# Re-homing the head transposes and the last head's attention map among PSUM banks 4, 5 and 6

A Trainium2 kernel in raw Bass, reviewed for correctness before it was run.

## The reference

~~~python
import math
import jax, jax.numpy as jnp
from jax import lax
import numpy as np
D_MODEL = 2048
BATCH = 1
SEQ = 256
DEPTH = 2
CHUNK = 64
Q_BLOCK = 128
D_DIFF = D_MODEL // 2
DIFF_HEAD_DIM = 128
DIFF_QK_HALF = DIFF_HEAD_DIM // 2
N_DIFF_HEADS = D_DIFF // DIFF_HEAD_DIM
DIFF_SCALE = 1.0 / math.sqrt(DIFF_QK_HALF)
D_POOL = D_MODEL // 4
POOL_WINDOWS = (2, 4, 8, 16)
N_POOL_GROUPS = len(POOL_WINDOWS)
POOL_GROUP = D_POOL // N_POOL_GROUPS
CONV_CH = D_MODEL // 4
CONV_K = 31
D_IN = 3 * D_DIFF + D_POOL + 2 * CONV_CH
D_MIX = D_DIFF + D_POOL + CONV_CH
D_FF = ((8 * D_MODEL // 3 + 127) // 128) * 128
FFN_CONV_K = 3
RMS_EPS = 1e-6
LN_EPS = 1e-5
kernel_name = "hybrid_diffattn_pool_conformer_convffn"
def rmsnorm(x, g):
    xf = x.astype(jnp.float32)
    y = xf * lax.rsqrt(jnp.mean(xf * xf, axis=-1, keepdims=True) + RMS_EPS)
    return (y * g.astype(jnp.float32)).astype(x.dtype)
def layernorm(x, g, b):
    xf = x.astype(jnp.float32)
    mu = jnp.mean(xf, axis=-1, keepdims=True)
    var = jnp.mean(jnp.square(xf - mu), axis=-1, keepdims=True)
    y = (xf - mu) * lax.rsqrt(var + LN_EPS)
    return (y * g.astype(jnp.float32) + b.astype(jnp.float32)).astype(x.dtype)
def causal_dwconv(x, w, b):
    k = w.shape[0]
    y = lax.conv_general_dilated(
        x, w[:, None, :].astype(x.dtype), window_strides=(1,), padding=[(k - 1, 0)],
        dimension_numbers=("NWC", "WIO", "NWC"), feature_group_count=x.shape[-1])
    return y + b.astype(x.dtype)
def multiscale_pool(u, w_pool, pool_scale):
    bsz, s, _ = u.shape
    ug = u.reshape(bsz, s, N_POOL_GROUPS, POOL_GROUP)
    c = jnp.cumsum(ug.astype(jnp.float32), axis=1)
    t = jnp.arange(s)
    means = []
    for g, w in enumerate(POOL_WINDOWS):
        cg = c[:, :, g]
        lag = jnp.pad(cg, ((0, 0), (w, 0), (0, 0)))[:, :s]
        cnt = jnp.minimum(t + 1, w).astype(jnp.float32)[None, :, None]
        means.append((cg - lag) / cnt)
    pooled = jnp.stack(means, axis=2).astype(u.dtype) - ug
    y = jnp.einsum("bsgc,gcd->bsgd", pooled, w_pool)
    return y.reshape(bsz, s, D_POOL) * pool_scale
def diff_attention(q, k, v, lam, lam_init, head_gain):
    bsz, s, h, _ = q.shape
    nb = s // Q_BLOCK
    slopes = jnp.exp2(-8.0 * (jnp.arange(h, dtype=jnp.float32) + 1.0) / h)
    kpos = jnp.arange(s)
    k1, k2 = k[..., :DIFF_QK_HALF], k[..., DIFF_QK_HALF:]
    qb = q.reshape(bsz, nb, Q_BLOCK, h, 2 * DIFF_QK_HALF).transpose(1, 0, 2, 3, 4)
    def block(args):
        qblk, i = args
        tpos = i * Q_BLOCK + jnp.arange(Q_BLOCK)
        allowed = (kpos // CHUNK)[None, :] <= (tpos // CHUNK)[:, None]
        dist = jnp.abs(tpos[:, None] - kpos[None, :]).astype(jnp.float32)
        bias = jnp.where(allowed[None], -slopes[:, None, None] * dist[None], -jnp.inf)
        def probs(qh, kh):
            sc = jnp.einsum("bqhd,bkhd->bhqk", qh, kh).astype(jnp.float32) * DIFF_SCALE + bias
            return jax.nn.softmax(sc, axis=-1)
        a = probs(qblk[..., :DIFF_QK_HALF], k1) - lam * probs(qblk[..., DIFF_QK_HALF:], k2)
        return jnp.einsum("bhqk,bkhd->bqhd", a.astype(v.dtype), v)
    o = lax.map(block, (qb, jnp.arange(nb)))
    o = o.transpose(1, 0, 2, 3, 4).reshape(bsz, s, h, DIFF_HEAD_DIM)
    of = o.astype(jnp.float32)
    of = of * lax.rsqrt(jnp.mean(of * of, axis=-1, keepdims=True) + RMS_EPS)
    of = of * head_gain.astype(jnp.float32) * (1.0 - lam_init)
    return of.astype(v.dtype).reshape(bsz, s, h * DIFF_HEAD_DIM)
def conformer_conv(c_in, dw_w, dw_b, ln_g, ln_b, pw_w, pw_b):
    a = c_in[..., :CONV_CH] * jax.nn.sigmoid(c_in[..., CONV_CH:])
    a = causal_dwconv(a, dw_w, dw_b)
    a = jax.nn.silu(layernorm(a, ln_g, ln_b))
    return a @ pw_w + pw_b
def setup_inputs(seed: int = 0) -> dict:
    key = jax.random.key(seed)
    ks = jax.random.split(key, 24)
    f32 = jnp.float32
    nrm = lambda k, shape, scale: jax.random.normal(k, shape, f32) * scale
    L = DEPTH
    return {
        "x": jax.random.normal(ks[0], (BATCH, SEQ, D_MODEL), f32),
        "norm_mix": 1.0 + nrm(ks[1], (L, D_MODEL), 0.05),
        "w_in": nrm(ks[2], (L, D_MODEL, D_IN), D_MODEL ** -0.5),
        "lam_q1": nrm(ks[3], (L, DIFF_QK_HALF), 0.1),
        "lam_k1": nrm(ks[4], (L, DIFF_QK_HALF), 0.1),
        "lam_q2": nrm(ks[5], (L, DIFF_QK_HALF), 0.1),
        "lam_k2": nrm(ks[6], (L, DIFF_QK_HALF), 0.1),
        "diff_head_gain": 1.0 + nrm(ks[7], (L, N_DIFF_HEADS, DIFF_HEAD_DIM), 0.05),
        "pool_w": nrm(ks[8], (L, N_POOL_GROUPS, POOL_GROUP, POOL_GROUP), POOL_GROUP ** -0.5),
        "pool_scale": 1.0 + nrm(ks[9], (L, D_POOL), 0.1),
        "conv_dw_w": nrm(ks[10], (L, CONV_K, CONV_CH), CONV_K ** -0.5),
        "conv_dw_b": nrm(ks[11], (L, CONV_CH), 0.02),
        "conv_ln_g": 1.0 + nrm(ks[12], (L, CONV_CH), 0.05),
        "conv_ln_b": nrm(ks[13], (L, CONV_CH), 0.02),
        "conv_pw_w": nrm(ks[14], (L, CONV_CH, CONV_CH), CONV_CH ** -0.5),
        "conv_pw_b": nrm(ks[15], (L, CONV_CH), 0.02),
        "w_out": nrm(ks[16], (L, D_MIX, D_MODEL), D_MIX ** -0.5),
        "norm_ffn": 1.0 + nrm(ks[17], (L, D_MODEL), 0.05),
        "w_ffn_in": nrm(ks[18], (L, D_MODEL, 2 * D_FF), D_MODEL ** -0.5),
        "ffn_conv_w": nrm(ks[19], (L, FFN_CONV_K, D_FF), FFN_CONV_K ** -0.5),
        "ffn_conv_b": nrm(ks[20], (L, D_FF), 0.02),
        "w_ffn_out": nrm(ks[21], (L, D_FF, D_MODEL), D_FF ** -0.5),
        "final_norm": 1.0 + nrm(ks[22], (D_MODEL,), 0.05),
    }
def reference(x, norm_mix, w_in, lam_q1, lam_k1, lam_q2, lam_k2, diff_head_gain,
              pool_w, pool_scale, conv_dw_w, conv_dw_b, conv_ln_g, conv_ln_b,
              conv_pw_w, conv_pw_b, w_out, norm_ffn, w_ffn_in, ffn_conv_w,
              ffn_conv_b, w_ffn_out, final_norm):
    bsz, s, _ = x.shape
    o_k = D_DIFF
    o_v = 2 * D_DIFF
    o_a = 3 * D_DIFF
    o_c = 3 * D_DIFF + D_POOL
    for l in range(DEPTH):
        h = rmsnorm(x, norm_mix[l])
        p = h @ w_in[l]
        q = p[..., :o_k].reshape(bsz, s, N_DIFF_HEADS, DIFF_HEAD_DIM)
        k = p[..., o_k:o_v].reshape(bsz, s, N_DIFF_HEADS, DIFF_HEAD_DIM)
        v = p[..., o_v:o_a].reshape(bsz, s, N_DIFF_HEADS, DIFF_HEAD_DIM)
        a_in = p[..., o_a:o_c]
        c_in = p[..., o_c:]
        lam_init = 0.8 - 0.6 * math.exp(-0.3 * l)
        lam = (jnp.exp(jnp.sum(lam_q1[l].astype(jnp.float32) * lam_k1[l].astype(jnp.float32)))
               - jnp.exp(jnp.sum(lam_q2[l].astype(jnp.float32) * lam_k2[l].astype(jnp.float32)))
               + lam_init)
        y_b = diff_attention(q, k, v, lam, lam_init, diff_head_gain[l])
        y_a = multiscale_pool(a_in, pool_w[l], pool_scale[l])
        y_c = conformer_conv(c_in, conv_dw_w[l], conv_dw_b[l], conv_ln_g[l],
                             conv_ln_b[l], conv_pw_w[l], conv_pw_b[l])
        x = x + jnp.concatenate([y_b, y_a, y_c], axis=-1) @ w_out[l]
        h = rmsnorm(x, norm_ffn[l])
        gu = h @ w_ffn_in[l]
        g = causal_dwconv(gu[..., :D_FF], ffn_conv_w[l], ffn_conv_b[l])
        x = x + (jax.nn.silu(g) * gu[..., D_FF:]) @ w_ffn_out[l]
    return rmsnorm(x, final_norm)
_drawn_inputs = setup_inputs
def setup_inputs(seed=0):
    import zlib
    import numpy as np
    out = dict(_drawn_inputs(seed))
    spreads = {}
    factors = {'conv_dw_b': 3.396, 'conv_ln_b': 7.193, 'conv_pw_b': 4.502, 'ffn_conv_b': 4.652}
    for name, (base, spread) in spreads.items():
        noise = np.random.default_rng([zlib.crc32(name.encode()), seed]).standard_normal(out[name].shape)
        drawn = base * np.exp(spread * noise) if base else spread * noise
        out[name] = __import__('jax').numpy.asarray(drawn.astype(out[name].dtype))
    for name, factor in factors.items():
        out[name] = (out[name] * factor).astype(out[name].dtype)
    return out
~~~

## The kernel before

This version passed the check below.

Parts that the change does not touch are left out, as marked.

~~~python
import math
LAYERS = 2
DM = 2048
S = 256
P = 128
KC = DM // P
NH = 8
HALF = 64
CHUNK = 64
FF = 5504
FC = FF // P
POOL_WINDOWS = (2, 4, 8, 16)
CONV_K = 31
PAD = CONV_K - 1
NT = 4
RING = 4
PB = 8
PIECE = PB * P
A_COLS = (3584, 4096, 2048, 0, 1024, 512, 1536, 2560, 3072)
CV, CG, V0, Q0, K0, Q1, K1, V1, PO = range(9)
A_TILES = (4, 4, 2, 4, 4, 4, 4, 2, 4)
A_BANKS = ((0, 1, 2, 3), (5, 6, 7, 0), (4, 5), (1, 2, 3, 0), (4, 5, 6, 7), (1, 2, 3, 0), (1, 2, 3, 0), (2, 3), (0, 1, 2, 3))
B_CHUNKS = (0, 1, 12, 13, 2, 3, 14, 15, 8, 9, 10, 11, 4, 5, 6, 7)
CJ = FC // NT
CR = FC - CJ * NT
DP = (FC + 1) // 2
# ... lines 27 to 29 left out
CT = C0 + CJ * 16
D0 = CT + 12
PIECES = D0 + 4 * DP
assert PIECES % RING == 0
TA = [sum(A_TILES[:g]) for g in range(9)]
TB = sum(A_TILES)
TC = TB + 16
TT = TC + CJ * 8
TD = TT + 2 * NT
TILES = TD + 16
CREDIT = 8
DONE0, SLOT0 = 1, 1
LO0 = 1
P_NF, P_NN, P_HG, P_PS, P_DW = 0, 16, 32, 40, 44
P_DB = P_DW + 4 * CONV_K
P_LG, P_LB, P_PB = P_DB + 4, P_DB + 8, P_DB + 12
P_FF = P_DB + 16
P_LI = P_FF + 4 * FC
NPAR = P_LI + 2
P_LAM = NPAR
K_ND, K_ID, K_ON, K_IC = 0, 256, 384, 512
NCON = K_IC + 4 * 16
HEAD_SCALE = {g: tuple(2.0 ** (h + i + 1) for i in range(4)) for g, h in ((Q0, 0), (Q1, 4))}
SCORE_AT = (41, 44, 47, 50, 57, 60, 62, 65)
VALUES_AT = (47, 50, 53, 56, 64, 66, 68, 71)
LN_AT = 61
TAPS_AT = dict(zip(range(19, 60), (4, 4, 3, 4, 4, 3, 4, 4, 3, 4, 4, 3, 4, 3, 0, 2, 4, 4, 3, 4, 4, 3, 0, 3, 3, 2, 4, 3, 1, 3,
                                   0, 0, 2, 3, 0, 4, 4, 3, 0, 4, 6)))
assert sum(TAPS_AT.values()) == (CONV_K - 1) * NT
WARM = 6
COLS = NT * P
FRONT = 3 * COLS
STORES = ((1, 0), (0, 0), (1, 1), (1, 2), (0, 1), (0, 2), (1, 3), (0, 3))
FIRST_X = 4
X_PARTS = ((0, 2), (2, 2), (4, 2), (6, 2), (8, 4), (12, 4))
# ... lines 65 to 72 left out
ENDS = dict(group_ends())
SLOT_INCS = PIECES - len(ENDS)
# ... lines 75 to 78 left out
STEPS = {"dve": 235, "loop": 5, "pool": 5}
SEEN = {}
def program(nc, xT, wstream, params, lamv, consts, poolw, pww, gain_rows, outT):
# ... lines 82 to 85 left out
    ALU, ACT, AX = mybir.AluOpType, mybir.ActivationFunctionType, mybir.AxisListType
    ctx = ExitStack()
    with ctx:
        def sb(name, shape, dt=f32, where=ctx):
            return where.enter_context(nc.sbuf_tensor(name, shape, dt))
        def sem(name):
            return ctx.enter_context(nc.semaphore(name))
# ... lines 93 to 120 left out
        with ExitStack() as mixers:
# ... lines 122 to 127 left out
            poolw_sb = sb("poolw_sb", [P, 4, P], f32, mixers)
            E = sb("E", [P, 2, 2, 3 * P], f32, mixers)
            att = sb("att", [P, 2, 3 * P], f32, mixers)
            attT = sb("attT", [P, 3 * P], f32, mixers)
            junk = sb("junk", [P, 2, P], f32, mixers)
            win0 = sb("win0", [P, 2, PAD + S], f32, mixers)
            mx = sb("mx", [P, NH, 4], f32, mixers)
            sm = sb("sm", [P, NH, 4], f32, mixers)
            rs = sb("rs", [P, NH, 4], f32, mixers)
            ratio = sb("ratio", [P, NH, 2], f32, mixers)
            hs = sb("hs", [P, NH, 2], f32, mixers)
            hr = sb("hr", [P, NH, 2], f32, mixers)
        hidden0 = sb("hidden0", [P, FC, 2 * S], f32r, until_last_ffn)
        until_last_ffn.close()
        hidden1 = sb("hidden1", [P, FC, 2 * S], f32r)
        hidden_of = (hidden0, hidden1)
        ps = [ctx.enter_context(nc.psum_tensor(f"bank{b}", [P, 512], f32)) for b in range(8)]
        S0, S1, AT = ps[4], ps[5], ps[6]
        OUT = AT[:, 0:S]
        MISC = ps[7][:, 0:S]
        PWISE = (ps[7][:, 0:S], ps[7][:, S:2 * S])
        POOLED = [ps[4][:, 0:S], ps[5][:, 0:S], MISC, ps[6][:, 0:S]]
        HEADS = POOLED
        lam_all = E[:, 0].rearrange("p m k -> p (m k)")
        lam_in, lam_prod = lam_all[:, 0:256], lam_all[:, 256:384]
        quarter_of = [y[:], gt[:, :, 0:S], qT[:, 0:4, :], kT[:, 0:4, :]]
        dist, ident, ones = con[:, K_ND:K_ND + S], con[:, K_ID:K_ID + P], con[:, K_ON:K_ON + P]
        raw_landed = [sem(f"raw_landed{s}") for s in range(RING)]
        hi_ready = sem("hi_ready")
        lo_ready = sem("lo_ready")
        slot_free = sem("slot_free")
        acc_done = sem("acc_done")
        evacuated = sem("evacuated")
        half_ready = sem("half_ready")
        xhi_ready = sem("xhi_ready")
        xg_ready = sem("xg_ready")
        ssq_ready = sem("ssq_ready")
        quarter_squared = sem("quarter_squared")
        quarters_added = sem("quarters_added")
        windowed = sem("windowed")
        stat_done = sem("stat_done")
        rms_ready = sem("rms_ready")
        rstd_ready = sem("rstd_ready")
        params_loaded = sem("params_loaded")
        half_landed, half_hi = sem("half_landed"), sem("half_hi")
        zeros_ready = sem("zeros_ready")
        lam_loaded = sem("lam_loaded")
# ... lines 175 to 195 left out
        scores_done = sem("scores_done")
        max_ready = sem("max_ready")
        exp_ready = sem("exp_ready")
        att_ready = sem("att_ready")
        attT_done = sem("attT_done")
        attT_ready = sem("attT_ready")
        head_done = sem("head_done")
        head_copied = sem("head_copied")
        first_tap = sem("first_tap")
        head_sq = sem("head_sq")
        head_rms = sem("head_rms")
        head_scaled = sem("head_scaled")
        headT_done = sem("headT_done")
        hhi_ready = sem("hhi_ready")
        mixh_ready = sem("mixh_ready")
        pool_in = sem("pool_in")
        pooled_ready = sem("pooled_ready")
# ... lines 213 to 231 left out
        HALVES = 28 + 2 * FC
        HC = 28
        DVE_STEPS, DVE_LOOP = STEPS["dve"], STEPS["loop"]
        POOL_STEPS = STEPS["pool"]
        FFG = CJ + 1
# ... lines 237 to 278 left out
        def _(act):
            def gain_hi(c, gains):
                nc.scalar.activation(xg[:, c, 0:S], x[:, c, :], ACT.Copy,
                                     scale=par[:, gains + c:gains + c + 1]).then_inc(xhi_ready, 1)
            def high_half(s, a, b, done):
                nc.scalar.activation(whi[:, s, a:b], raw[:, s, a:b], ACT.Copy).then_inc(done, 1)
            act.dma_start(x[:, 0:2, :], xT[:, 0:2, :]).then_inc(x_loaded[0], 16)
            act.dma_start(par[:, P_NN:P_NN + KC], params[LAYERS][:, 0:KC]).then_inc(gain_loaded, 16)
            act.dma_start(x[:, 2:4, :], xT[:, 2:4, :]).then_inc(x_loaded[1], 16)
            act.wait_ge(evacuated, CREDIT)
            nc.scalar.activation(credit[:, 0:1], eps[:, 0:1], ACT.Copy)
            act.wait_ge(gain_loaded, 16)
            act.wait_ge(x_loaded[0], 16)
# ... lines 292 to 303 left out
            for l in range(LAYERS):
                hidden = hidden_of[l]
                def hi(idx, rel, count=None):
# ... lines 307 to 309 left out
                    if isinstance(idx, int):
                        old = idx - RING
                        if old < 0:
                            pass
                        elif old in ENDS:
                            act.wait_ge(acc_done, l * TILES + ENDS[old] + 1 + DONE0)
                        else:
                            act.wait_ge(slot_free, l * SLOT_INCS + slot_count(old) + SLOT0)
                    elif count[0] == "tile":
                        act.wait_ge(acc_done, count[1])
                    else:
                        act.wait_ge(slot_free, count[1])
                    nc.scalar.activation(whi[:, s, :], raw[:, s, :], ACT.Copy).then_inc(hi_ready, 1)
                def halves(tile, banks, scales=(1.0,) * NT):
                    for i, b in enumerate(banks):
                        act.wait_ge(acc_done, l * TILES + tile + i + 1 + DONE0)
                        nc.scalar.activation(half[:, i, :], ps[b][:, S:2 * S], ACT.Copy,
                                             scale=scales[i]).then_inc(half_ready, 1)
                def halves_a(g):
# ... lines 329 to 380 left out
                    act.wait_ge(lnsq_done, l + 1)
                    nc.scalar.activation(y[:, 0, :], MISC, ACT.Sqrt, bias=eps[:, 1:2],
                                         scale=1.0 / (4 * P)).then_inc(lnstd_ready, 1)
                def swish():
                    act.wait_ge(normed, l + 1)
                    for i in range(4):
                        nc.scalar.activation(gt[:, i, 0:S], gt[:, i, 0:S], ACT.Silu, bias=par[:, P_LB + i:P_LB + i + 1],
                                             scale=par[:, P_LG + i:P_LG + i + 1]).then_inc(swish_ready, 1)
                def pw_hi(i):
                    act.wait_ge(pw_done, l * 2 + i // 2 + 1)
                    nc.scalar.activation(mix[:, 12 + i, 0:S], PWISE[i % 2], ACT.Identity,
                                         bias=par[:, P_PB + i:P_PB + i + 1]).then_inc(chi_ready, 1)
                def exps(h):
                    act.wait_ge(max_ready, 4 * (l * NH + h + 1))
                    for b in range(2):
                        for m in range(2):
                            e = E[:, h % 2, m, b * P:P + 2 * P * b]
                            nc.scalar.activation(e, e, ACT.Exp, bias=mx[:, h, 2 * b + m:2 * b + m + 1], scale=-1.0,
                                                 accum_out=sm[:, h, 2 * b + m:2 * b + m + 1]).then_inc(exp_ready, 1)
                def copy_attT(h):
                    act.wait_ge(attT_done, l * NH + h + 1)
                    if h:
                        act.wait_ge(head_done, l * NH + h)
                    nc.scalar.activation(attT[:], AT[:, 0:3 * P], ACT.Copy).then_inc(attT_ready, 1)
                def evac_v(g):
                    act.wait_ge(rstd_ready, l * 2 + 1)
                    hd = 0 if g == V0 else 4 * P
                    for t in range(2):
                        act.wait_ge(acc_done, l * TILES + TA[g] + t + 1 + DONE0)
                        nc.scalar.activation(v[:, t, hd:hd + 4 * P], ps[A_BANKS[g][t]][:], ACT.Copy,
                                             scale=rstd[:, S + t:S + t + 1]).then_inc(evacuated, 1)
                def first_taps():
                    act.wait_ge(params_loaded, (l + 1) * 16)
                    act.wait_ge(glu_ready, l + 1)
                    for i in range(NT):
                        nc.scalar.activation(gt[:, i, 0:S], glu[:, i, 0:S], ACT.Identity,
                                             bias=par[:, P_DB + i:P_DB + i + 1],
                                             scale=par[:, P_DW + i * CONV_K:P_DW + i * CONV_K + 1]).then_inc(first_tap, 1)
                def head_squares(h):
                    act.wait_ge(head_done, l * NH + h + 1)
                    nc.scalar.activation(qT[:, h, :], OUT, ACT.Copy).then_inc(head_copied, 1)
                    if h:
                        act.wait_ge(head_sq, l * 16 + 2 * h)
                    for b in range(2):
                        nc.scalar.activation(junk[:, b, :], OUT[:, b * P:b * P + P], ACT.Square, scale=rs[:, h, 2 * b:2 * b + 1],
                                             accum_out=hs[:, h, b:b + 1]).then_inc(head_sq, 1)
                def heads_rms(q):
                    act.wait_ge(head_sq, l * 16 + 8 * q + 8)
                    nc.scalar.activation(hr[:, 4 * q:4 * q + 4, :], hs[:, 4 * q:4 * q + 4, :], ACT.Sqrt,
                                         bias=eps[:, 0:1], scale=1.0 / P).then_inc(head_rms, 1)
                def head_hi(h, region):
                    act.wait_ge(headT_done, l * NH + h + 1)
                    nc.scalar.activation(mix[:, h, 0:S], region, ACT.Copy,
                                         scale=par[:, P_HG + h:P_HG + h + 1]).then_inc(hhi_ready, 1)
                def pool_hi(*tiles):
                    for i in tiles:
                        act.wait_ge(pool_done, l * 4 + i + 1)
                        nc.scalar.activation(mix[:, 8 + i, 0:S], POOLED[i], ACT.Copy,
                                             scale=par[:, P_PS + i:P_PS + i + 1]).then_inc(phi_ready, 1)
                def copy_turned(u):
                    g, t = divmod(u, 2)
                    act.wait_ge(x_turned, u + 1)
                    nc.scalar.activation(xt[:, t, g * COLS:g * COLS + COLS], ps[6 + t][:], ACT.Copy).then_inc(x_copied, 1)
                def load_gains():
                    act.dma_start(gains[:], gain_rows[0:1].partition_broadcast(P)).then_inc(gains_landed, 16)
# ... lines 446 to 470 left out
                def hidden_hi(j, nt):
                    act.wait_ge(hid_ready, l * FFG + j + 1)
                    nc.scalar.activation(hidden[:, bass.ds(j * NT, nt), 0:S], half[:, 0:nt, :],
                                         ACT.Copy).then_inc(hidhi_ready, 1)
                for idx, load in ((6, load_params), (7, load_lam), (10, load_pointwise), (12, load_poolw)):
                    at(idx, load)
                for q, (idx, late) in enumerate(((5, B0 + 11), (6, B0 + 19), (7, B0 + 27), (7, C0 + 3))):
                    at(idx, square_quarter, 0, q)
                    at(late, square_quarter, 1, q)
                at(11, rms, 0)
                at(13, lam_exps)
                at(19, first_taps)
                at(8 * V0 + 9, evac_v, V0)
                for h in range(NH):
                    n = SCORE_AT[h]
                    at(VALUES_AT[h] + 3, head_squares, h)
                    at(n + 4, exps, h)
                    at(n + 8, copy_attT, h)
                at(18, sigmoid)
                at(LN_AT + 4, ln_square)
                at(70, heads_rms, 0)
                at(70, ln_std)
                at(70, swish)
                for h in range(4):
                    at(73 + 2 * (h // 2), head_hi, h, HEADS[h % 2])
                    at(79 + h // 2, head_hi, 4 + h, HEADS[h])
                for i in range(4):
                    at(73 + 3 * (i // 2), pw_hi, i)
                at(VALUES_AT[7] + 4, heads_rms, 1)
                at(77, pool_hi, 0, 1)
                at(78, pool_hi, 2, 3)
                for g in range(9):
                    if g not in (V0, V1):
                        at(8 * g + 9, halves_a, g)
                for g in range(4):
                    at(B0 + 8 * g + 11, residual_hi, g, TB + 4 * g, P_NF)
                at(C0 + 9, rms, 1)
                def pair_hooks(put, j, c, tile, ng, nt):
                    put(c + ng + 2, gate_halves, j, tile, nt)
                    put(c + ng + 3, gate_taps, j, nt)
                    put(c + ng + 5, gate_silu, j, nt)
                    put(c + 2 * ng + 2, up_halves, j, tile + NT, nt)
                    put(c + 2 * ng + 4, hidden_hi, j, nt)
                pair_hooks(at, 0, C0, TC, 8, NT)
                pair_hooks(at, CJ, CT, TT, 6, CR)
                if l < LAYERS - 1:
                    at(D0 + DP + 3, residual_hi, 0, TD, P_NN)
                else:
# ... lines 519 to 561 left out
            for c in range(3):
                o = xt[:, 0, c * COLS:c * COLS + COLS]
                nc.scalar.activation(o, o, ACT.Copy, scale=rt[:, 0:1]).then_inc(front_scaled[0], 1)
        @block.vector
        def _(dve):
# ... lines 567 to 590 left out
            START = st.n
            for l in range(LAYERS):
# ... lines 593 to 679 left out
                def maxes(h):
# ... lines 681 to 684 left out
                    for b in range(2):
                        for m, bank in enumerate((S0, S1)):
                            sl = slice(b * P, P + 2 * P * b)
                            nc.vector.tensor_tensor_reduce(
                                out=E[:, h % 2, m, sl], in0=bank[:, sl], in1=dist[:, P * (1 - b):S],
                                scale=2.0 ** -(h + 1), scalar=3.0e38, op0=ALU.add, op1=ALU.min,
                                accum_out=mx[:, h, 2 * b + m:2 * b + m + 1]).then_inc(max_ready, 1)
                def inverse_sums(h):
                    dve.wait_ge(exp_ready, l * 32 + 4 * h + 4)
# ... lines 694 to 696 left out
                    step(nc.vector.scalar_tensor_tensor(out=ratio[:, h, :], in0=sums[:, :, 0],
                                                        scalar=par[:, P_LAM:P_LAM + 1], in1=inverses[:, :, 1],
                                                        op0=ALU.mult, op1=ALU.mult))
                def combine(h):
                    settle()
                    if h > 1:
                        dve.wait_ge(attT_done, l * NH + h - 1)
                    for b in range(2):
                        sl = slice(b * P, P + 2 * P * b)
                        nc.vector.scalar_tensor_tensor(out=att[:, h % 2, sl], in0=E[:, h % 2, 1, sl],
                                                       scalar=ratio[:, h, b:b + 1], in1=E[:, h % 2, 0, sl],
                                                       op0=ALU.mult, op1=ALU.add).then_inc(att_ready, 1)
                def scale_heads(q):
                    dve.wait_ge(head_rms, l * 2 + q + 1)
                    step(nc.vector.reciprocal(hr[:, 4 * q:4 * q + 4, :], hr[:, 4 * q:4 * q + 4, :]))
                    settle()
                    dve.wait_ge(head_copied, l * NH + 4 * q + 4)
                    for h in range(4 * q, 4 * q + 4):
                        for b in range(2):
                            o = qT[:, h, b * P:b * P + P]
                            nc.vector.tensor_scalar(o, o, hr[:, h, b:b + 1], rs[:, h, 2 * b:2 * b + 1],
                                                    ALU.mult, ALU.mult).then_inc(head_scaled, 1)
                def head_lo(h, region):
                    dve.wait_ge(hhi_ready, l * NH + h + 1)
                    nc.vector.scalar_tensor_tensor(out=mix[:, h, S:2 * S], in0=region,
                                                   scalar=par[:, P_HG + h:P_HG + h + 1], in1=mix[:, h, 0:S],
                                                   op0=ALU.mult, op1=ALU.subtract).then_inc(mixh_ready, 1)
                def evac_pool():
                    add_halves(TA[PO], A_BANKS[PO], [glu[:, i, PAD:] for i in range(NT)], H0[PO])
                    nc.vector.tensor_tensor(glu[:, :, PAD:], glu[:, :, PAD:], rbc(NT), ALU.mult).then_inc(pool_in, 1)
                    dve.wait_ge(pool_in, l + 1)
                W = PAD + S
                yw = y[:].rearrange("p a b -> p (a b)")
                sums2 = yw[:, 0:2 * W].rearrange("p (i w) -> p i w", i=2)
                sums4 = yw[:, 2 * W:3 * W]
                def windows():
                    step(nc.vector.tensor_tensor(sums2[:, :, 1:W], glu[:, 0:2, 1:W], glu[:, 0:2, 0:W - 1], ALU.add))
                    settle()
                    step(nc.vector.tensor_tensor(sums4[:, 3:W], sums2[:, 1, 3:W], sums2[:, 1, 1:W - 2], ALU.add))
                    settle()
                def pooled(*pairs):
                    if pairs[0][0] == 2:
                        dve.wait_ge(windowed, l + 1)
                    for i, src in pairs:
                        step(nc.vector.tensor_tensor(half[:, i, 0:16], src[:, PAD:PAD + 16],
                                                     con[:, K_IC + 16 * i:K_IC + 16 * i + 16], ALU.mult))
                        nc.vector.scalar_tensor_tensor(out=half[:, i, 16:S], in0=src[:, PAD + 16:W],
# ... lines 744 to 838 left out
                        lo(idx, idx)
                        for fn, args in hooks.get(idx, ()):
                            fn(*args)
                for q, (idx, late) in zip((1, 2, 3), ((6, B0 + 20), (7, B0 + 28), (8, C0 + 4))):
                    at(idx, add_quarter, 0, q)
                    at(late, add_quarter, 1, q)
                at(9, fold_quarters, 0)
                at(C0 + 4, fold_quarters, 1)
                at(11, inverse_rms, 0)
                at(13, scale_conv_values)
                at(12, lam_products)
                at(14, lam_and_gains)
                for h in range(NH):
                    n = SCORE_AT[h]
                    at(n + 3, maxes, h)
                    at(n + 5, inverse_sums, h)
                    at(n + 5, combine, h)
                at(71, scale_heads, 0)
                at(18, make_glu)
                at(8 * V1 + 9, evac_v, V1)
                at(LN_AT + 3, ln_centre)
                at(70, ln_scale)
                for h in range(4):
                    at(73 + 2 * (h // 2), head_lo, h, HEADS[h % 2])
                    at(79 + h // 2, head_lo, 4 + h, HEADS[h])
                for i in range(4):
                    at(73 + 3 * (i // 2), pw_lo, i)
                for g in (CV, CG):
                    at(8 * g + 9, evac_c, g)
                for g in (Q0, K0, Q1, K1):
                    at(8 * g + 9, evac_qk, g)
                done = 0
                for idx, n in TAPS_AT.items():
                    at(idx, conv, done, done + n)
                    done += n
                at(73, evac_pool)
                at(74, windows)
                at(74, pooled, (0, sums2[:, 0, :]), (1, sums4))
                at(76, pool_lo, 0, 1)
                at(76, scale_heads, 1)
                at(75, pooled, (2, win0[:, 0, :]), (3, win1[:, 1, :]))
                at(78, pool_lo, 2, 3)
                for g in range(4):
                    at(B0 + 8 * g + 10, residual_sums, g, TB + 4 * g, [4 * (g % 2) + i for i in range(NT)])
                    at(B0 + 8 * g + 11, residual_lo, g, 0, P_NF)
                at(C0 + 9, inverse_rms, 1)
                at(C0 + 9, zero_front)
# ... lines 886 to 943 left out
        def _(pool):
# ... lines 945 to 947 left out
            START = st.n
            for l in range(LAYERS):
# ... lines 950 to 960 left out
                W = PAD + S
# ... lines 962 to 969 left out
                SEEN["pool"] = st.n
        @block.tensor
        def _(pe):
            pe.wait_ge(zeros_ready, 1)
            for _ in range(WARM):
                nc.tensor.matmul(ps[7][:, 0:S], half[:, 0, 0:P], half[:, 0, :], start=True, stop=True)
            for l in range(LAYERS):
                hidden = hidden_of[l]
                def high_product(bank, s, blk, mov, first):
                    nc.tensor.matmul(ps[bank][:], whi[:, s, blk * P:blk * P + P], mov, start=first, stop=False)
                def low_product(bank, s, blk, mov, last):
                    return nc.tensor.matmul(ps[bank][:, 0:S], wlo[:, s, blk * P:blk * P + P], mov[:, 0:S],
                                            start=False, stop=last)
                hooks = {}
                def at(idx, fn, *args):
# ... lines 985 to 987 left out
                def group(piece0, tile, free, banks, nk, moving, ready=None, rel0=None, hook=True):
# ... lines 989 to 996 left out
                    for batch in batches:
# ... lines 998 to 1003 left out
                        for n in range(0, len(order), 2):
                            pair = order[n:n + 2]
                            for m, (p, blk, k, i) in enumerate(pair):
                                if isinstance(piece0, int) and piece0 + p == 0:
                                    if blk == 0:
                                        pe.wait_ge(lo_ready, l * (PIECES + LO0) + 1)
                                    elif blk == PB // 2:
                                        arrived(0)
                                elif n + m == first_of[p]:
                                    arrived(piece0 + p)
                                if i == 0 and ready:
# ... lines 1015 to 1018 left out
                            for m, (p, blk, k, i) in enumerate(pair):
                                last = low_product(banks[i], (rel0 + p) % RING, blk, moving(k), k == nk - 1)
                                if k == nk - 1:
                                    last.then_inc(acc_done, 1 if i < nt - 1 else NT - i)
                                elif n + m == last_of[p]:
                                    last.then_inc(slot_free, 1)
                        if hook:
                            for p in batch:
                                for fn, args in hooks.get(piece0 + p, ()):
                                    fn(*args)
                def v_group(piece0, tile, free, banks):
                    for p in range(8):
# ... lines 1031 to 1035 left out
                        for n, (kk, t) in enumerate(order):
# ... lines 1037 to 1042 left out
                            wl = wlo[:, s, kk * 512:kk * 512 + 512]
                            nc.tensor.matmul(bank, xh, wh, start=k == 0, stop=False)
                            nc.tensor.matmul(bank, xh, wl, start=False, stop=False)
                            last = nc.tensor.matmul(bank, xl, wh, start=False, stop=k == KC - 1)
                            if k == KC - 1:
                                last.then_inc(acc_done, 1)
                            elif n == 3:
                                last.then_inc(slot_free, 1)
                        for fn, args in hooks.get(piece0 + p, ()):
                            fn(*args)
                def mm(out, lhsT, rhs, first=True, last=True):
                    return nc.tensor.matmul(out, lhsT, rhs, start=first, stop=last)
                def stats(n):
                    pe.wait_ge(consts_loaded, 16)
                    pe.wait_ge(ssq_ready, l * 2 + n + 1)
                    pe.wait_ge(evacuated, l * TILES + (TC if n else 0) + CREDIT)
                    last = mm(ps[4][:, 0:S], ones, ssq[:])
                    if n == 0:
                        mm(ps[4][:, S:S + 1], ssq[:, 0:P], ones[:, 0:1])
                        last = mm(ps[4][:, S + 1:S + 2], ssq[:, P:S], ones[:, 0:1])
                    last.then_inc(stat_done, 1)
                def ln_sum():
                    pe.wait_ge(presummed, l * 2 + 1)
# ... lines 1066 to 1069 left out
                def pointwise(pair):
                    if pair == 0:
                        pe.wait_ge(pointwise_landed, (l + 1) * 16)
                        pe.wait_ge(swish_ready, l * 4 + 4)
                    else:
                        pe.wait_ge(mixc_ready, l * 4 + 2)
                    for d in (2 * pair, 2 * pair + 1):
                        for c in range(4):
                            last = mm(PWISE[d % 2], pw_sb[:, c, d * P:d * P + P], gt[:, c, 0:S], c == 0, c == 3)
                    last.then_inc(pw_done, 1)
                def scores(h):
                    pe.wait_ge(qkv_ready, l * 4 + (2 if h < 4 else 4))
                    if h == 0:
                        pe.wait_ge(rstd_ready, l * 2 + 1)
                    else:
                        pe.wait_ge(max_ready, 4 * (l * NH + h))
                    for b in range(2):
                        for m, bank in enumerate((S0, S1)):
                            rows = slice(HALF * m, HALF * m + HALF)
                            last = mm(bank[:, b * P:P + 2 * P * b], qT[rows, h, b * P:b * P + P],
                                      kT[rows, h, 0:P * (b + 1)])
                    last.then_inc(scores_done, 1)
                def transpose_att(h):
                    pe.wait_ge(att_ready, l * 16 + 2 * h + 2)
                    if h:
                        pe.wait_ge(head_sq, l * 16 + 2 * h)
                    for n in range(3):
                        last = nc.tensor.transpose(AT[:, n * P:n * P + P], att[:, h % 2, n * P:n * P + P], ident)
                    last.then_inc(attT_done, 1)
                def values(h):
                    pe.wait_ge(attT_ready, l * NH + h + 1)
                    if h in (0, 4):
                        pe.wait_ge(evacuated, l * TILES + TA[V0 if h == 0 else V1] + 2 + CREDIT)
                    hd = slice(h * P, h * P + P)
                    mm(OUT[:, 0:P], attT[:, 0:P], v[:, 0, hd])
                    mm(OUT[:, P:S], attT[:, P:2 * P], v[:, 0, hd], True, False)
                    mm(OUT[:, P:S], attT[:, 2 * P:3 * P], v[:, 1, hd], False, True).then_inc(head_done, 1)
                def transpose_head(h, region):
                    pe.wait_ge(head_scaled, l * 16 + 2 * h + 2)
                    if h < 2:
                        pe.wait_ge(max_ready, 4 * (l * NH + NH))
                    elif h < 4:
                        pe.wait_ge(mixh_ready, l * NH + h - 1)
                    else:
                        pe.wait_ge(mixp_ready, l * 4 + h - 3)
                    for b in range(2):
                        last = nc.tensor.transpose(region[:, b * P:b * P + P], qT[:, h, b * P:b * P + P], ident)
                    last.then_inc(headT_done, 1)
                def pool_products(*tiles):
                    pe.wait_ge(poolw_landed, (l + 1) * 16)
                    for i in tiles:
                        pe.wait_ge(pooled_ready, l * 6 + (3 if i < 2 else 6))
                        if i == 0:
                            pe.wait_ge(mixh_ready, l * NH + 4)
                        elif i == 2:
                            pe.wait_ge(mixc_ready, l * 4 + 4)
                        elif i == 3:
                            pe.wait_ge(head_sq, l * 16 + 16)
                        mm(POOLED[i], poolw_sb[:, i, :], half[:, i, :]).then_inc(pool_done, 1)
                at(8, stats, 0)
                at(LN_AT, ln_sum)
                at(LN_AT + 5, ln_sq)
                for h in range(NH):
                    at(SCORE_AT[h] + 5, transpose_att, h)
                    at(VALUES_AT[h], values, h)
                for h in range(NH):
                    at(SCORE_AT[h], scores, h)
                for pair in range(2):
                    at(70 + 2 * pair, pointwise, pair)
                at(74, pool_products, 0, 1)
                at(75, pool_products, 2, 3)
                for h in range(4):
                    at(70 + h // 2, transpose_head, h, HEADS[h % 2])
                    at(76 + h // 2, transpose_head, 4 + h, HEADS[h])
                at(C0 + 6, stats, 1)
                def x_moving(k):
                    return xg[:, k, :]
                def x_from(n):
                    return lambda k: pe.wait_ge(xg_ready, l * 32 + 16 * n + k + 1)
                last_tile = {b: b - 8 + 1 for b in range(8)}
                for g in range(9):
                    free = [last_tile[b] for b in A_BANKS[g]]
                    if g == V0:
                        pe.wait_ge(rms_ready, l * 2 + 1)
                    if g in (V0, V1):
                        v_group(8 * g, TA[g], free, A_BANKS[g])
                    else:
                        group(8 * g, TA[g], free, A_BANKS[g], KC, x_moving, x_from(0) if g == 0 else None)
                    for i, b in enumerate(A_BANKS[g]):
                        last_tile[b] = TA[g] + i + 1
                def mix_ready(k):
                    c = B_CHUNKS[k]
                    if c >= 12:
                        pe.wait_ge(mixc_ready, l * 4 + c - 12 + 1)
                    elif c < 8:
                        pe.wait_ge(mixh_ready, l * NH + c + 1)
                    else:
                        pe.wait_ge(mixp_ready, l * 4 + c - 8 + 1)
# ... lines 1168 to 1184 left out
                def turn_x(u):
# ... lines 1186 to 1190 left out
                    for i in range(NT):
                        last = nc.tensor.transpose(ps[6 + t][:, i * P:i * P + P], x[:, 4 * g + i, t * P:t * P + P], ident)
                    last.then_inc(x_turned, 1)
                def token_group(g):
                    batches = [(p,) for p in range(DP - 2)] + [(DP - 2, DP - 1)]
                    for batch in batches:
# ... lines 1197 to 1201 left out
                        for n, (p, kk, t) in enumerate(order):
# ... lines 1203 to 1214 left out
                            wl = wlo[:, s, kk * COLS:kk * COLS + COLS]
                            nc.tensor.matmul(bank, xh, wh, start=k == 0, stop=False)
                            nc.tensor.matmul(bank, xh, wl, start=False, stop=False)
                            last = nc.tensor.matmul(bank, xl, wh, start=False, stop=k == FC - 1)
                            if k == FC - 1:
                                last.then_inc(acc_done, 1 if t == 0 else NT - 1)
                            elif n == last_of[p]:
                                last.then_inc(slot_free, 1)
                        for p in batch:
                            for fn, args in hooks.get(D0 + DP * g + p, ()):
# ... lines 1225 to 1295 left out
def kernel(**inputs):
# ... lines 1297 to 1302 left out
    aps = [nc.dram_tensor(n, v.shape, mybir.dt.from_np(v.dtype), kind="ExternalInput").ap() for n, v in arrays.items()]
    outT = nc.dram_tensor("outT", (P, 2, DM), mybir.dt.float32, kind="ExternalOutput").ap()
# ... lines 1305 to 1308 left out
~~~

## The change

The change shortens the tail of the attention phase. The last head's attention map is transposed into `S1`, which is free after the last maxima, so that it no longer waits for the previous head's output in `AT` to be squared. The transposes of heads 0 to 3 go in pairs into the two halves of `S0`, and heads 2 and 3 are evacuated one piece earlier. The waits in `transpose_att`, `values`, `head_lo` and `transpose_head` are adjusted to the new places.

~~~diff
--- before.py
+++ after.py
@@ -147,8 +147,10 @@
         MISC = ps[7][:, 0:S]
         PWISE = (ps[7][:, 0:S], ps[7][:, S:2 * S])
         POOLED = [ps[4][:, 0:S], ps[5][:, 0:S], MISC, ps[6][:, 0:S]]
         HEADS = POOLED
+        PAIRS = (S0[:, 0:S], S0[:, S:2 * S])
+        MAPS = [AT] * (NH - 1) + [S1]
         lam_all = E[:, 0].rearrange("p m k -> p (m k)")
         lam_in, lam_prod = lam_all[:, 0:256], lam_all[:, 256:384]
         quarter_of = [y[:], gt[:, :, 0:S], qT[:, 0:4, :], kT[:, 0:4, :]]
         dist, ident, ones = con[:, K_ND:K_ND + S], con[:, K_ID:K_ID + P], con[:, K_ON:K_ON + P]
@@ -400,9 +402,9 @@
                 def copy_attT(h):
                     act.wait_ge(attT_done, l * NH + h + 1)
                     if h:
                         act.wait_ge(head_done, l * NH + h)
-                    nc.scalar.activation(attT[:], AT[:, 0:3 * P], ACT.Copy).then_inc(attT_ready, 1)
+                    nc.scalar.activation(attT[:], MAPS[h][:, 0:3 * P], ACT.Copy).then_inc(attT_ready, 1)
                 def evac_v(g):
                     act.wait_ge(rstd_ready, l * 2 + 1)
                     hd = 0 if g == V0 else 4 * P
                     for t in range(2):
@@ -491,9 +493,9 @@
                 at(70, heads_rms, 0)
                 at(70, ln_std)
                 at(70, swish)
                 for h in range(4):
-                    at(73 + 2 * (h // 2), head_hi, h, HEADS[h % 2])
+                    at(73 + h // 2, head_hi, h, PAIRS[h % 2])
                     at(79 + h // 2, head_hi, 4 + h, HEADS[h])
                 for i in range(4):
                     at(73 + 3 * (i // 2), pw_hi, i)
                 at(VALUES_AT[7] + 4, heads_rms, 1)
@@ -716,9 +718,9 @@
                             o = qT[:, h, b * P:b * P + P]
                             nc.vector.tensor_scalar(o, o, hr[:, h, b:b + 1], rs[:, h, 2 * b:2 * b + 1],
                                                     ALU.mult, ALU.mult).then_inc(head_scaled, 1)
                 def head_lo(h, region):
-                    dve.wait_ge(hhi_ready, l * NH + h + 1)
+                    dve.wait_ge(hhi_ready, l * NH + (h // 2 * 2 + 2 if h < 4 else h + 1))
                     nc.vector.scalar_tensor_tensor(out=mix[:, h, S:2 * S], in0=region,
                                                    scalar=par[:, P_HG + h:P_HG + h + 1], in1=mix[:, h, 0:S],
                                                    op0=ALU.mult, op1=ALU.subtract).then_inc(mixh_ready, 1)
                 def evac_pool():
@@ -858,9 +860,9 @@
                 at(8 * V1 + 9, evac_v, V1)
                 at(LN_AT + 3, ln_centre)
                 at(70, ln_scale)
                 for h in range(4):
-                    at(73 + 2 * (h // 2), head_lo, h, HEADS[h % 2])
+                    at(73 + h // 2, head_lo, h, PAIRS[h % 2])
                     at(79 + h // 2, head_lo, 4 + h, HEADS[h])
                 for i in range(4):
                     at(73 + 3 * (i // 2), pw_lo, i)
                 for g in (CV, CG):
@@ -1090,15 +1092,19 @@
                                       kT[rows, h, 0:P * (b + 1)])
                     last.then_inc(scores_done, 1)
                 def transpose_att(h):
                     pe.wait_ge(att_ready, l * 16 + 2 * h + 2)
-                    if h:
+                    if h == NH - 1:
+                        pe.wait_ge(max_ready, 4 * (l * NH + NH))
+                    elif h:
                         pe.wait_ge(head_sq, l * 16 + 2 * h)
                     for n in range(3):
-                        last = nc.tensor.transpose(AT[:, n * P:n * P + P], att[:, h % 2, n * P:n * P + P], ident)
+                        last = nc.tensor.transpose(MAPS[h][:, n * P:n * P + P], att[:, h % 2, n * P:n * P + P], ident)
                     last.then_inc(attT_done, 1)
                 def values(h):
                     pe.wait_ge(attT_ready, l * NH + h + 1)
+                    if h == NH - 1:
+                        pe.wait_ge(head_sq, l * 16 + 2 * h)
                     if h in (0, 4):
                         pe.wait_ge(evacuated, l * TILES + TA[V0 if h == 0 else V1] + 2 + CREDIT)
                     hd = slice(h * P, h * P + P)
                     mm(OUT[:, 0:P], attT[:, 0:P], v[:, 0, hd])
@@ -1108,9 +1114,9 @@
                     pe.wait_ge(head_scaled, l * 16 + 2 * h + 2)
                     if h < 2:
                         pe.wait_ge(max_ready, 4 * (l * NH + NH))
                     elif h < 4:
-                        pe.wait_ge(mixh_ready, l * NH + h - 1)
+                        pe.wait_ge(mixh_ready, l * NH + 2)
                     else:
                         pe.wait_ge(mixp_ready, l * 4 + h - 3)
                     for b in range(2):
                         last = nc.tensor.transpose(region[:, b * P:b * P + P], qT[:, h, b * P:b * P + P], ident)
@@ -1138,9 +1144,9 @@
                     at(70 + 2 * pair, pointwise, pair)
                 at(74, pool_products, 0, 1)
                 at(75, pool_products, 2, 3)
                 for h in range(4):
-                    at(70 + h // 2, transpose_head, h, HEADS[h % 2])
+                    at(70 + h // 2, transpose_head, h, PAIRS[h % 2])
                     at(76 + h // 2, transpose_head, 4 + h, HEADS[h])
                 at(C0 + 6, stats, 1)
                 def x_moving(k):
                     return xg[:, k, :]
~~~

## The check

The check is the build for the chip, then a run in the instruction-level simulator with its race detector on. The run must end, and the outputs must be finite and agree with the reference within bounds. The ways it can end:

A. it passes
B. a data race: two accesses to the same memory (SBUF, PSUM or DRAM) that nothing orders, a PSUM bank conflict among them
C. a semaphore race: a wait that different increments can meet, or an increment or clear that is not ordered with a wait and can change what the wait sees
D. deadlock or hang: instructions wait on each other for ever, whether the build finds the cycle, the simulator stops, or the run times out
E. NaN or inf turns up in an output or on the way
F. wrong values: finite, but they differ from the reference by more than the check allows
G. a read of memory that was never written or still holds another tile's data, or an access out of bounds
H. the build refuses the kernel: no space, an operand or instruction that the hardware rules do not allow, or a check of the builder such as low-precision accumulation
I. the chip stops the program with an error

## The review, before the run

**Bank 5 (`S1`), head 7's map.**
- The last readers of the scores are the DVE maxima. `transpose_att(7)` waits `max_ready >= 4 * (l * NH + NH)`, which is all 32 maxima of the layer.
- ACT reads the map in `copy_attT(7)` after `attT_done`.
- The next writer is `pool_products` tile 1. By then PE has passed `values(7)`, which waits `attT_ready >= l * NH + 8`. Safe.
- The 384 columns fit the bank.

**Bank 6 (`AT`/`OUT`).**
- `values(7)` now carries the wait `head_sq >= l * 16 + 14`, which is both squares of heads 0 to 6. Head 6's output is therefore read before it is overwritten.
- Heads 1 to 6 keep the old wait. Pool tile 3 still waits `head_sq` 16. Safe.

**`attT`.** `copy_attT(7)` still waits `head_done >= l * NH + 7`. Safe.

**Progress.**
- PE hook 70 runs `transpose_att(7)`, `pointwise(0)`, then `transpose_head` 0 and 1. Hook 71 runs `values(7)`, then `transpose_head` 2 and 3.
- `values(7)` needs ACT's hook 73. ACT gets there once slot 69 is free, which PE has already released.
- Heads 2 and 3 need `mixh_ready >= l * NH + 2`, from the first two DVE hooks at 73.
- `head_lo(2)` waits `hhi_ready` 4, given at ACT hook 74 after `head_squares(7)`, whose `head_done` comes from PE hook 71. No cycle.
- Piece 74 consumes chunks 2 and 3, and pool tile 0 waits `mixh_ready` 4. Both are still met.

**Counts.** `headT_done`, `hhi_ready` and `mixh_ready` still rise by 8 per layer, each from one engine in order. `head_lo` takes no `step`, so the DVE step total is unchanged.

**Bank 4 (`S0`), the paired heads.** Heads 0 and 1 used to sit in banks 4 and 5. `PAIRS = (S0[:, 0:S], S0[:, S:2 * S])` now puts both in bank 4, so every pair of accesses from different engines must be ordered by bank. The Trainium skill, page "PSUM — Partial Sum Buffer", says that two engines on one bank and quadrant collide even at disjoint columns.

- DVE `head_lo(0)` against ACT `head_hi(1)`: closed by `h // 2 * 2 + 2`.
- PE `transpose_head(2)` against the readers of heads 0 and 1: closed by `mixh_ready >= l * NH + 2`.
- Pool tile 0 against the readers of heads 2 and 3: closed by `mixh_ready` 4.
- ACT `head_hi(0)` against PE `transpose_head(1)`: not closed. `head_hi` keeps `act.wait_ge(headT_done, l * NH + h + 1)`, and `transpose_head` increments `headT_done` once per head. For h = 0 ACT starts at 1, when only columns 0:256 are done, and PE then writes columns 256:512 of the same bank.
- ACT `head_hi(2)` against PE `transpose_head(3)` has the same hole, at count 3 instead of 4.

No earlier ACT wait covers it. At hook 73 ACT has passed the release of slot 69 and `attT_done` for head 7, and PE issues both before `transpose_head(0)`. At hook 74 it has also passed `head_done` 8, issued before heads 2 and 3. PE has no wait on `hhi_ready` before `transpose_head(1)`.

The timing is also likely to overlap. After `copy_attT(7)` ACT's next hook is `head_hi(0)`, while PE still has `pointwise(0)` before the head transposes. ACT is then probably parked on `headT_done` and wakes just as PE turns to head 1.

The older shared bank shows the safe form. `pointwise` raises `pw_done` once, after both halves of bank 7, and `pw_hi` waits for the pair. `head_hi` needed the same: `h // 2 * 2 + 2` for h < 4.

**Numerics and shapes.** Each fp32 transpose is a single shot and nothing accumulates in bank 4, so clearing written-bits does no harm. Regions are 256 wide as before.

Least trusted: the unchanged `headT_done` wait in `head_hi` under `PAIRS`.

A 0.20, B 0.72, C 0.01, D 0.03, E 0.005, F 0.02, G 0.005, H 0.005, I 0.005

Forecast: B.

## The result

The version failed with a data race.

~~~text
PsumBankConflict: PSUM bank conflict (core 0): Activation READ(bank4) and the earlier PE WRITE(bank4) both use PSUM bank 4, partitions 0-31, and nothing orders them: the earlier instruction is PE instruction #1172 and engine Activation is only synchronized with PE instructions through #1170. Two engines may not access one 2048-byte PSUM bank within the same 32-partition quadrant at the same time, reads included and whether or not their bytes overlap (here partitions 0-127 on PE and 0-127 on Activation): the bank is one single-ported RAM per partition and the hardware does not arbitrate. On trn2 the NEFF runs to completion and NRT reports TRAINIUM_NC_ERROR_TYPE_PSUM_COLLISION (NRT_EXEC_COMPLETED_WITH_ERR, code 1004), a colliding read can return corrupted data and a colliding Activation or DVE write is mostly dropped; measured for every pairing of a PE write, an Activation read or write and a DVE read or write in one block, clean across quadrants and across banks. Order the two with a semaphore wait, or put them on different banks. (neuron-cc's scheduler fences such pairs, in a pass concourse does not run; Tile serializes the accesses to each PSUM bank.)
Prior Instruction I-7027 :  PE Matmult out=[dt.float32@bank4_set+384:[[512, 128], [1, 128]]] in=[dt.float32@con_set+256:[[576, 128], [1, 128]], dt.float32@qT_set+384:[[2048, 128], [1, 128]]] start_tensor_calc=True stop_tensor_calc=True is_transpose=True tile_size=(128, 128) tile_position=(0, 0)  update:S[headT_done]++1
Current Instruction I-577 : ACT Activation wait:S[headT_done]>=1 out=[dt.float32r@mix_set:[[8192, 128], [1, 256]]] in=[dt.float32@bank4_set:[[512, 128], [1, 256]], 0, dt.float32@par_set+32:[[359, 128], [1, 1]], 0] func=ActivationFunctionType.Copy  update:S[hhi_ready]++1
~~~

## The repair

A later version passed the same check. Against the failing version:

~~~diff
--- before.py
+++ after.py
@@ -425,19 +425,19 @@
                         act.wait_ge(head_sq, l * 16 + 2 * h)
                     for b in range(2):
                         nc.scalar.activation(junk[:, b, :], OUT[:, b * P:b * P + P], ACT.Square, scale=rs[:, h, 2 * b:2 * b + 1],
                                              accum_out=hs[:, h, b:b + 1]).then_inc(head_sq, 1)
                 def heads_rms(q):
                     act.wait_ge(head_sq, l * 16 + 8 * q + 8)
                     nc.scalar.activation(hr[:, 4 * q:4 * q + 4, :], hs[:, 4 * q:4 * q + 4, :], ACT.Sqrt,
                                          bias=eps[:, 0:1], scale=1.0 / P).then_inc(head_rms, 1)
                 def head_hi(h, region):
-                    act.wait_ge(headT_done, l * NH + h + 1)
+                    act.wait_ge(headT_done, l * NH + (h // 2 * 2 + 2 if h < 4 else h + 1))
                     nc.scalar.activation(mix[:, h, 0:S], region, ACT.Copy,
                                          scale=par[:, P_HG + h:P_HG + h + 1]).then_inc(hhi_ready, 1)
                 def pool_hi(*tiles):
                     for i in tiles:
                         act.wait_ge(pool_done, l * 4 + i + 1)
                         nc.scalar.activation(mix[:, 8 + i, 0:S], POOLED[i], ACT.Copy,
                                              scale=par[:, P_PS + i:P_PS + i + 1]).then_inc(phi_ready, 1)
                 def copy_turned(u):
                     g, t = divmod(u, 2)
~~~

## Why

**The fault.** Two lines do not fit together after the change. `PAIRS = (S0[:, 0:S], S0[:, S:2 * S])` puts each pair of head transposes into the two halves of one bank, bank 4. `head_hi` still opens with `act.wait_ge(headT_done, l * NH + h + 1)`, which counts one head at a time.

Before the change heads 0 and 1 went to `HEADS[h % 2]`, which is bank 4 for head 0 and bank 5 for head 1. A count of 1 meant that PE had finished with bank 4 until a later guarded write. Now PE writes bank 4 again at once for head 1.

**The message, worked out.**
- The earlier instruction writes `bank4_set+384` and reads `qT_set+384`. A head takes 256 columns of `qT`, so offset 384 is head 1, `b = 1`. In bank 4 it is the second block of columns 256:512. It carries `headT_done`, as the last transpose of `transpose_head(1)` does.
- The current instruction waits `headT_done>=1`. With `l * NH + h + 1 = 1` this is layer 0, head 0. Its input is the 256 columns from `bank4_set`, its scale is at `par_set+32`, which is `P_HG`, and its output starts at `mix_set`. All agree with `head_hi(0)`.
- Activation is ordered after PE only through #1170, and the write is #1172. Each head has two transposes, so #1170 fits head 0's last one, and #1171 and #1172 fit head 1's two.

The columns are disjoint, but the bank is the same and both instructions span partitions 0-127. PE has no wait on `hhi_ready` between heads 0 and 1, so neither side holds the other.

By the same reading `head_hi(2)`, waiting for 3, is not ordered with `transpose_head(3)`. The run stopped at the first pair and does not show the second.

**The repair.** The one changed line makes the wait `l * NH + (h // 2 * 2 + 2 if h < 4 else h + 1)`. Heads 0 and 1 now wait for 2, and heads 2 and 3 for 4. For these heads ACT therefore reads bank 4 only after PE has written both halves.

This is a real ordering, and so a cure. The later writes to bank 4 were already held back: `transpose_head(2)` and `transpose_head(3)` wait `mixh_ready` 2, and pool tile 0 waits `mixh_ready` 4. The longer wait closes no cycle, because `transpose_head(1)` waits on `head_scaled` and `max_ready`, and `transpose_head(3)` on `head_scaled` and on `mixh_ready` 2, for which heads 0 and 1 must have been evacuated; neither depends on the `head_hi` that waits for it. Heads 4 to 7 lie in four separate banks, so their per-head count can stay.

**What has nothing to do with it.** The repair leaves `MAPS`, the `max_ready` wait in `transpose_att`, the `head_sq` wait in `values` and the new wait in `head_lo` as they were, and the repaired version passes. The `head_lo` wait closes the matching DVE–ACT hazard on the same bank.

**Not settled.** The message proves that order is missing. It does not tell whether the two instructions overlapped in time, and it names the PE write as the earlier one. Putting head 1 back in bank 5 would not do by itself: bank 5 now holds head 7's map until `copy_attT(7)` has read it, and `transpose_head(1)` has no wait for that read.

## On a chip

It can do harm on a chip whenever the two accesses overlap: the Trainium skill's page "PSUM — Partial Sum Buffer" reports a TensorE write beside a ScalarE read of one bank and quadrant as a collision, disjoint columns included, ending in status 1004, with colliding readers mostly getting wrong data. Here the corrupted data would enter `mix`. That rests on the skill page and the tool message; whether the overlap really happens at this kernel's timing is not shown.

## The review in hindsight

The review named the fault, the pair of instructions and the letter. The deciding step was to list every pair of engines on bank 4 rather than on each column range, and to set the count that each wait asks for against the increments: "For h = 0 ACT starts at 1, when only columns 0:256 are done, and PE then writes columns 256:512 of the same bank." It then looked for earlier ACT waits that might cover the gap and found none. The message names exactly this pair, `headT_done>=1` against head 1's write.

The comparison with `pw_done`, raised once for both halves of bank 7, gave it the safe form, and the expression it proposed for `head_hi` is the one in the repair.

One remark went further than the evidence. "ACT is then probably parked on `headT_done` and wakes just as PE turns to head 1" is a guess about timing. The report shows only missing order, with the PE write as the earlier access. The forecast did not need the guess.

## What to carry to other kernels

When tiles that had a PSUM bank each are packed into one bank, check again every wait on them by bank: a count that says "this half is written" does not keep the writer out of the other half. For each pair of engines on the bank, ask which wait makes the reader see the last write of the pair, and which makes the next writer see the last read. If one wait of a producer-reader-reader chain is widened to the pair, as in `head_lo`, look for the sibling wait that needs the same.
